# A change to a kernel

A Trainium2 kernel in Tile. Each change is traced through the code before it is run; then its result is given, and at the end why.

## The inputs

From the reference program:

~~~python
D_MODEL = 2048
BATCH = 1
SEQ = 256
DEPTH = 1
HEAD_DIM = 128
MIX_WIDTH = D_MODEL
MOBA_WIDTH = MIX_WIDTH // 2
MOBA_HEADS = MOBA_WIDTH // HEAD_DIM
MOBA_BLOCK = 256
MOBA_TOPK = 3
MOBA_QCHUNK = 32
DIFF_WIDTH = MIX_WIDTH - MOBA_WIDTH
DIFF_V_DIM = 2 * HEAD_DIM
DIFF_HEADS = DIFF_WIDTH // DIFF_V_DIM
DIFF_QK_DIM = HEAD_DIM
DIFF_QK_WIDTH = DIFF_HEADS * 2 * DIFF_QK_DIM
DIFF_QBLOCK = 128
IN_SIZES = (MOBA_WIDTH, MOBA_WIDTH, MOBA_WIDTH, DIFF_QK_WIDTH, DIFF_QK_WIDTH, DIFF_WIDTH)
IN_WIDTH = sum(IN_SIZES)
N_GROUPS = 4
EXPERTS_PER_GROUP = 8
N_EXPERTS = N_GROUPS * EXPERTS_PER_GROUP
EXPERT_TOPK = 2
D_EXPERT = D_MODEL // 4
RMS_EPS = 1e-6
ALIBI_MAX_BIAS = 8.0
kernel_name = "hymba_moba_diffattn_hmoe"
_drawn_inputs = setup_inputs
def setup_inputs(seed: int = 0) -> dict:
    key = jax.random.key(seed)
    ks = jax.random.split(key, 20)
    f32 = jnp.float32
    nrm = lambda k, shape, s: jax.random.normal(k, shape, f32) * s
    L = DEPTH
    return {
        "x": jax.random.normal(ks[0], (BATCH, SEQ, D_MODEL), f32),
        "norm_mix_w": 1.0 + nrm(ks[1], (L, D_MODEL), 0.02),
        "w_in": nrm(ks[2], (L, D_MODEL, IN_WIDTH), D_MODEL ** -0.5),
        "lambda_q1": nrm(ks[3], (L, DIFF_QK_DIM), 0.1),
        "lambda_k1": nrm(ks[4], (L, DIFF_QK_DIM), 0.1),
        "lambda_q2": nrm(ks[5], (L, DIFF_QK_DIM), 0.1),
        "lambda_k2": nrm(ks[6], (L, DIFF_QK_DIM), 0.1),
        "diff_subln_w": 1.0 + nrm(ks[7], (L, DIFF_V_DIM), 0.02),
        "w_out": nrm(ks[8], (L, MIX_WIDTH, D_MODEL), MIX_WIDTH ** -0.5),
        "norm_ffn_w": 1.0 + nrm(ks[9], (L, D_MODEL), 0.02),
        "w_router_group": nrm(ks[10], (L, D_MODEL, N_GROUPS), D_MODEL ** -0.5),
        "b_router_group": nrm(ks[11], (L, N_GROUPS), 0.01),
        "w_router_expert": nrm(ks[12], (L, D_MODEL, N_EXPERTS), D_MODEL ** -0.5),
        "b_router_expert": nrm(ks[13], (L, N_EXPERTS), 0.01),
        "w_gate": nrm(ks[14], (L, N_EXPERTS, D_MODEL, D_EXPERT), D_MODEL ** -0.5),
        "w_up": nrm(ks[15], (L, N_EXPERTS, D_MODEL, D_EXPERT), D_MODEL ** -0.5),
        "w_down": nrm(ks[16], (L, N_EXPERTS, D_EXPERT, D_MODEL), D_EXPERT ** -0.5),
        "norm_final_w": 1.0 + nrm(ks[17], (D_MODEL,), 0.02),
    }
def setup_inputs(seed=0):
    import zlib
    import numpy as np
    out = dict(_drawn_inputs(seed))
    spreads = {}
    factors = {'b_router_group': 8.0,
     'b_router_expert': 11.331,
     'norm_final_w': 22.642,
     'diff_subln_w': 3.133,
     'norm_ffn_w': 3.766}
    for name, (base, spread) in spreads.items():
        noise = np.random.default_rng([zlib.crc32(name.encode()), seed]).standard_normal(out[name].shape)
        drawn = base * np.exp(spread * noise) if base else spread * noise
        out[name] = __import__('jax').numpy.asarray(drawn.astype(out[name].dtype))
    for name, factor in factors.items():
        out[name] = (out[name] * factor).astype(out[name].dtype)
    return out
~~~

## The kernel

This version passes the check below. Parts that the changes do not touch are left out, as marked.

~~~python
from contextlib import ExitStack
import concourse.bass as bass
import concourse.tile as tile
from concourse import mybir
from concourse.bass import ds
from concourse.masks import make_identity
from concourse._compat import with_exitstack
F32 = mybir.dt.float32
F32R = mybir.dt.float32r
BF16 = mybir.dt.bfloat16
I32 = mybir.dt.int32
AF = mybir.ActivationFunctionType
ALU = mybir.AluOpType
AX = mybir.AxisListType
PSUM = bass.MemoryType.PSUM
P = 128
T = 256
NTT = T // P
D = 2048
NK = D // P
W_IN = 6144
CH = 512
NDC = D // CH
EPS = 1e-6
LAMBDA_INIT = 0.8 - 0.6
QSCALE = P ** -0.5
MASK = -1e30
NE = 32
NGRP = 4
EPG = 8
F = 512
NF = F // P
C = 32
EB = 4
NITEM = 16
N_RING = 12
QA, KA, VA, QB, KB, VB = (i * 1024 for i in range(6))
def row_broadcast(src, offset, n):
    return bass.AP(tensor=src.tensor, offset=src.offset + offset, ap=[[0, P], [1, n]])
@with_exitstack
def hybrid_trunk_kernel(ctx: ExitStack, tc: tile.TileContext, x, norm_mix_w, w_in, lambda_q1, lambda_k1,
                        lambda_q2, lambda_k2, diff_subln_w, w_out, norm_ffn_w, w_router_group,
                        b_router_group, w_router_expert, b_router_expert, w_gate, w_up, w_down,
                        norm_final_w, out):
    nc = tc.nc
    x, out, w_in, w_out = x[0], out[0], w_in[0], w_out[0]
    w_gate, w_up, w_down = w_gate[0], w_up[0], w_down[0]
    const = ctx.enter_context(tc.tile_pool(name="const", bufs=1))
    big = ctx.enter_context(tc.tile_pool(name="big", bufs=1))
    work = ctx.enter_context(tc.tile_pool(name="work", bufs=2))
    psum = ctx.enter_context(tc.tile_pool(name="psum", bufs=4, space=PSUM))
    uid = [0]
    def nm(s):
        uid[0] += 1
        return f"{s}_{uid[0]}"
    def ps(tag, shape):
        return psum.tile(shape, F32, tag=tag, name=nm("ps" + tag), bufs=4)
    def wt(tag, shape, dtype=F32, bufs=2):
        return work.tile(shape, dtype, tag=tag, name=nm(tag), bufs=bufs)
    def ring(shape, dtype=F32):
        return big.tile(shape, dtype, tag="ring", name=nm("ring"), bufs=N_RING)
    def ct(shape, name, dtype=F32):
        return const.tile(shape, dtype, name=name)
    def rsqrt(dst, v, tag):
        n = list(dst.shape)
        t = wt(tag, n, bufs=1)
        nc.vector.tensor_scalar(dst.bitcast(I32), v.bitcast(I32), -0.5, 1597463007.0, op0=ALU.mult, op1=ALU.add)
        for _ in range(3):
            nc.vector.tensor_mul(t, dst, dst)
            nc.vector.tensor_mul(t, t, v)
            nc.vector.tensor_scalar(t, t, -0.5, 1.5, op0=ALU.mult, op1=ALU.add)
            nc.vector.tensor_mul(dst, dst, t)
    xa = const.tile([P, NTT, D], F32, name="xa")
    x_v = x.rearrange("(a p) d -> p a d", p=P)
    def load_x(c):
        nc.sync.dma_start(xa[:, :, c * CH:(c + 1) * CH], x_v[:, :, c * CH:(c + 1) * CH])
    load_x(0)
    rows = wt("junk", [34, P], bufs=1)
    nc.scalar.dma_start(rows[0:16, :], norm_mix_w[0].rearrange("(k p) -> k p", p=P))
    nc.scalar.dma_start(rows[16:18, :], diff_subln_w[0].rearrange("(k p) -> k p", p=P))
    nc.scalar.dma_start(rows[18:34, :], norm_ffn_w[0].rearrange("(k p) -> k p", p=P))
    ident = ct([P, P], "ident")
    make_identity(nc, ident)
    cols = ct([P, 34], "cols")
    pc = ps("B", [P, 34])
    nc.tensor.transpose(pc, rows, ident[0:34, 0:34])
    nc.vector.tensor_copy(cols, pc)
    nmix, nsub, nffn = cols[:, 0:16], cols[:, 16:18], cols[:, 18:34]
    xh = [ring([P, 8, T], F32R) for _ in range(2)]
    xl = [ring([P, 8, T], F32R) for _ in range(2)]
    ssx = ct([P, NTT, NDC], "ssx")
    def x_chunk(c):
        for kp in range(2 * c, 2 * c + 2):
            pt = ps("B", [P, 2, T])
            for k in range(2):
                kt = 2 * kp + k
                for t in range(NTT):
                    nc.tensor.transpose(pt[:, k, t * P:(t + 1) * P], xa[:, t, kt * P:(kt + 1) * P], ident)
            for k in range(2):
                kt = 2 * kp + k
                h, l = xh[kt // 8][:, kt % 8, :], xl[kt // 8][:, kt % 8, :]
                nc.scalar.activation(h, pt[:, k, :], AF.Copy, scale=nmix[:, kt:kt + 1])
                nc.vector.scalar_tensor_tensor(l, pt[:, k, :], nmix[:, kt:kt + 1], h.bitcast(F32),
                                               op0=ALU.mult, op1=ALU.subtract)
    def x_stats(c):
        for t in range(NTT):
            junk = wt("junk", [P, CH], bufs=1)
            nc.scalar.activation(junk, xa[:, t, c * CH:(c + 1) * CH], AF.Square,
                                 accum_out=ssx[:, t, c:c + 1])
    def load_w(src, k0, c0, nk=4, parts=1):
        piece = ring([P, nk, CH])
        n = nk // parts
        for i in range(parts):
            nc.sync.dma_start(piece[:, i * n:(i + 1) * n, :],
                              src[(k0 + i * n) * P:(k0 + (i + 1) * n) * P, c0:c0 + CH]
                              .rearrange("(k p) c -> p k c", p=P))
        return piece
    def product(pts, lh, ll, piece, first, last):
        for kp in range(2):
            whl = wt("w8", [P, 2, 2, CH], F32R)
            wh, wl = whl[:, 0], whl[:, 1]
            w = piece[:, 2 * kp:2 * kp + 2, :]
            nc.scalar.activation(wh, w, AF.Copy)
            nc.vector.tensor_tensor(wl, w, wh.bitcast(F32), op=ALU.subtract)
            for k in range(2):
                kt = 2 * kp + k
                st, sp = first and kt == 0, last and kt == 3
                for t in range(NTT):
                    nc.tensor.matmul(pts[t], lh(kt, t), wh[:, k, :], start=st, stop=False)
                    nc.tensor.matmul(pts[t], lh(kt, t), wl[:, k, :], start=False, stop=False)
                    nc.tensor.matmul(pts[t], ll(kt, t), wh[:, k, :], start=False, stop=sp)
    def x_lhs(tiles, q):
        return lambda kt, t: tiles[(4 * q + kt) // 8][:, (4 * q + kt) % 8, t * P:(t + 1) * P]
    rstd = ct([P, NTT], "rstd")
    rstdq = ct([P, NTT], "rstdq")
    def make_rstd():
        v = wt("var", [P, NTT], bufs=1)
        nc.vector.tensor_reduce(v, ssx, axis=AX.X, op=ALU.add)
        nc.vector.tensor_scalar(v, v, 1.0 / D, EPS, op0=ALU.mult, op1=ALU.add)
        rsqrt(rstd, v, "rsq_a")
        nc.vector.tensor_scalar(rstdq, rstd, QSCALE, None, op0=ALU.mult)
    def project(col0, dst, scale, first=False):
        pts = [ps("A", [P, CH]) for _ in range(NTT)]
        for q in range(4):
            if first and q > 0:
                load_x(q)
            piece = load_w(w_in, 4 * q, col0, parts=2 if first and q == 0 else 1)
            if first:
                x_chunk(q)
            product(pts, x_lhs(xh, q), x_lhs(xl, q), piece, q == 0, q == 3)
        if first:
            for q in range(4):
                x_stats(q)
            make_rstd()
        for t in range(NTT):
            nc.scalar.activation(dst[:, t, :], pts[t], AF.Copy, scale=scale[:, t:t + 1])
    dist = ct([P, 3 * P], "dist")
    lam = ct([P, 1], "lam")
    def attention_consts():
        nc.gpsimd.iota(dist[:, 0:P], pattern=[[1, P]], base=0, channel_multiplier=-1,
                       allow_small_or_imprecise_dtypes=True)
        nc.gpsimd.iota(dist[:, P:3 * P], pattern=[[1, T]], base=-P, channel_multiplier=-1,
                       allow_small_or_imprecise_dtypes=True)
        nc.gpsimd.affine_select(dist[:, 0:P], dist[:, 0:P], pattern=[[-1, P]], compare_op=ALU.is_ge,
                                fill=MASK, base=0, channel_multiplier=1)
        nc.gpsimd.affine_select(dist[:, P:3 * P], dist[:, P:3 * P], pattern=[[-1, T]], compare_op=ALU.is_ge,
                                fill=MASK, base=P, channel_multiplier=1)
        lv = wt("junk", [P, 4, P], bufs=1)
        for i, v in enumerate((lambda_q1, lambda_q2, lambda_k1, lambda_k2)):
            nc.scalar.dma_start(lv[:, i, :], row_broadcast(v, 0, P))
        nc.vector.tensor_mul(lv[:, 0:2, :], lv[:, 0:2, :], lv[:, 2:4, :])
        ls = wt("lams", [P, 2], bufs=1)
        nc.vector.tensor_reduce(ls, lv[:, 0:2, :], axis=AX.X, op=ALU.add)
        nc.scalar.activation(ls, ls, AF.Exp)
        nc.vector.tensor_sub(lam, ls[:, 0:1], ls[:, 1:2])
        nc.vector.tensor_scalar(lam, lam, LAMBDA_INIT, None, op0=ALU.add)
    QT = (slice(0, P), slice(P, 3 * P))
    def bias_of(slope):
        b = wt("bias", [P, 3 * P])
        nc.gpsimd.tensor_scalar(b, dist, slope, None, op0=ALU.mult)
        return b
    def softmax(qk, c0, bias):
        pt = ps("B", [P, 2, T])
        for i in range(2):
# ... lines 185 to 188 left out
        sc = ps("B", [P, 3 * P])
# ... lines 190 to 192 left out
        mx = wt("smax", [P, NTT], bufs=4)
# ... lines 194 to 203 left out
    def transposed(pr):
        pt = ps("B", [P, 3, P])
        for i in range(3):
            nc.tensor.transpose(pt[:, i, :], pr[:, i * P:(i + 1) * P], ident)
        aT = wt("aT", [P, 3, P])
        nc.scalar.activation(aT, pt, AF.Copy)
        return aT
    def moba_head(qk, v, j, slope, mx, ft):
        pr, rs = softmax(qk, j * P, bias_of(slope))
        for t in range(NTT):
            nc.vector.tensor_scalar(pr[:, QT[t]], pr[:, QT[t]], rs[:, t:t + 1], None, op0=ALU.mult)
        aT = transposed(pr)
        po = ps("B", [P, T])
        nc.tensor.matmul(po, v[:, 0, j * P:(j + 1) * P], aT[:, 0:2, :].rearrange("p a t -> p (a t)"),
                         start=True, stop=False)
        nc.tensor.matmul(po[:, P:T], v[:, 1, j * P:(j + 1) * P], aT[:, 2, :], start=False, stop=True)
        nc.scalar.activation(mx[:, 0, ft, :], po, AF.Copy)
        nc.vector.tensor_tensor(mx[:, 1, ft, :], po, mx[:, 0, ft, :].bitcast(F32), op=ALU.subtract)
    def diff_head(qk, v, j, slope, mx, ft):
        bias = bias_of(slope)
        p1, r1 = softmax(qk, 2 * j * P, bias)
# ... lines 225 to 232 left out
        po = ps("B", [P, NTT, 2 * P])
# ... lines 234 to 247 left out
        pt = ps("B", [P, 2, T])
# ... lines 249 to 256 left out
    def projections(cq, ck, cv, first=False):
        qk = big.tile([P, 2, NTT, CH], F32, tag="qk", name=nm("qk"), bufs=2)
        v = big.tile([P, NTT, CH], F32, tag="v", name=nm("v"), bufs=2)
        project(cq, qk[:, 0], rstdq, first)
        project(ck, qk[:, 1], rstd)
        project(cv, v, rstd)
        return qk, v
    def attention(kind, half, qk, v):
        mx = big.tile([P, 2, 4, T], F32R, tag="mx", name=nm("mx"), bufs=3)
        if kind == "diff":
            for j in range(2):
                diff_head(qk, v, j, 2.0 ** (-2 * (2 * half + j + 1)), mx, 2 * j)
        else:
            for j in range(4):
                moba_head(qk, v, j, 2.0 ** (-(4 * half + j + 1)), mx, j)
        return mx
    def out_product(mx, ft0, done=None):
        for dc in range(NDC):
            pts = [ps("A", [P, CH]) for _ in range(NTT)]
            piece = load_w(w_out, ft0, dc * CH)
            product(pts, lambda kt, t: mx[:, 0, kt, t * P:(t + 1) * P],
                    lambda kt, t: mx[:, 1, kt, t * P:(t + 1) * P], piece, True, True)
            for t in range(NTT):
                xs = xa[:, t, dc * CH:(dc + 1) * CH]
                nc.vector.tensor_add(xs, xs, pts[t])
            if done is not None:
                done(dc)
    wrs = ct([P, NK, 36], "wrs")
    bias36 = ct([P, 36], "bias36")
    nfp = ct([P, NK], "nfp")
    iota1 = ct([P, P], "iota1")
    desc8 = ct([P, NE], "desc8")
    desc4 = ct([P, NGRP], "desc4")
    sel36 = ct([P, 36], "sel36")
    before = ct([P, P], "before", BF16)
    ones = ct([P, P], "ones", BF16)
    upto = ct([NE, NE], "upto")
    def router_consts():
        nc.gpsimd.dma_start(wrs[:, :, 0:4], w_router_group[0].rearrange("(k p) g -> p k g", p=P))
        nc.gpsimd.dma_start(wrs[:, :, 4:36], w_router_expert[0].rearrange("(k p) g -> p k g", p=P))
        nc.vector.tensor_tensor(wrs, wrs, nffn[:, :, None].to_broadcast([P, NK, 36]), op=ALU.mult)
        nc.gpsimd.dma_start(bias36[:, 0:4], row_broadcast(b_router_group, 0, 4))
        nc.gpsimd.dma_start(bias36[:, 4:36], row_broadcast(b_router_expert, 0, NE))
        nc.gpsimd.dma_start(nfp, norm_ffn_w[0].rearrange("(p k) -> p k", k=NK))
        kw = dict(allow_small_or_imprecise_dtypes=True)
        nc.gpsimd.iota(iota1, pattern=[[1, P]], base=1, channel_multiplier=0, **kw)
        nc.gpsimd.iota(desc8, pattern=[[0, NGRP], [-1, EPG]], base=EPG, channel_multiplier=0, **kw)
        nc.gpsimd.iota(desc4, pattern=[[-1, NGRP]], base=NGRP, channel_multiplier=0, **kw)
        nc.vector.tensor_add(sel36, ident[:, 0:36], ident[:, 64:100])
        nc.vector.memset(ones, 1.0)
        nc.gpsimd.affine_select(before, ones, pattern=[[1, P]], compare_op=ALU.is_gt, fill=0.0,
                                base=0, channel_multiplier=-1)
        ones_f = wt("ones_f", [NE, NE], bufs=1)
        nc.vector.memset(ones_f, 1.0)
        nc.gpsimd.affine_select(upto, ones_f, pattern=[[1, NE]], compare_op=ALU.is_ge, fill=0.0,
                                base=0, channel_multiplier=-1)
    ss2 = ct([P, NTT, NDC], "ss2")
    pl = [None]
    def router_chunk(dc):
        if dc == 0:
            pl[0] = ps("B", [P, T])
        for kp in range(2 * dc, 2 * dc + 2):
            pt = ps("B", [P, 2, T])
# ... lines 320 to 333 left out
    rstd2 = ct([P, NTT], "rstd2")
    hp = []
    comb = ct([P, NTT, NGRP, EPG], "comb")
    mask = ct([P, NTT, NGRP, EPG], "mask", BF16)
    posm = ct([P, NTT, NE], "posm")
    def bc(ap, shape):
        while len(ap.shape) < len(shape):
            ap = ap[..., None]
        return ap.to_broadcast(shape)
    def route():
        v = wt("var", [P, NTT], bufs=1)
        nc.vector.tensor_reduce(v, ss2, axis=AX.X, op=ALU.add)
        nc.vector.tensor_scalar(v, v, 1.0 / D, EPS, op0=ALU.mult, op1=ALU.add)
        rsqrt(rstd2, v, "rsq_a")
        lgT = wt("qkT", [P, T])
        nc.vector.memset(lgT, 0.0)
        for k in range(2):
            nc.vector.tensor_copy(lgT[64 * k:64 * k + 36, :], pl[0][64 * k:64 * k + 36, :])
        for t in range(NTT):
            h = big.tile([P, NK, P], F32, tag="mx", name=nm("hp"), bufs=3)
            nc.scalar.activation(h, xa[:, t, :].rearrange("t (p k) -> t k p", k=NK), AF.Copy,
                                 scale=rstd2[:, t:t + 1])
            hp.append(h)
        pg = ps("B", [P, NTT, 36])
        for t in range(NTT):
            nc.tensor.matmul(pg[:, t, :], lgT[:, t * P:(t + 1) * P], sel36, start=True, stop=True)
        lg = wt("lg", [P, NTT, 36], bufs=1)
        for t in range(NTT):
            nc.vector.scalar_tensor_tensor(lg[:, t, :], pg[:, t, :], rstd2[:, t:t + 1], bias36,
                                           op0=ALU.mult, op1=ALU.add)
        S4, S8 = [P, NTT, NGRP], [P, NTT, NGRP, EPG]
        def r4(name):
            return wt("r_" + name, S4, bufs=1)
        def r8(name):
            return wt("r_" + name, S8, bufs=1)
        d8 = desc8[:, None, :].to_broadcast([P, NTT, NE])
        def flat(ap):
            return ap.rearrange("p a g e -> p a (g e)")
        ex = wt("r_ex", [P, NTT, 2, NGRP], bufs=1)
        el = lg[:, :, 4:36].rearrange("p a (g e) -> p a g e", e=EPG)
        m1 = r4("m1")
        nc.vector.tensor_reduce(m1, el, axis=AX.X, op=ALU.max)
        es = r8("es")
        nc.vector.tensor_tensor(es, el, bc(m1, S8), op=ALU.subtract)
        oh1 = r8("oh1")
        nc.vector.scalar_tensor_tensor(flat(oh1), flat(es), 0.0, d8, op0=ALU.is_equal, op1=ALU.mult)
        q1 = r4("q1")
        nc.vector.tensor_reduce(q1, oh1, axis=AX.X, op=ALU.max)
        nc.vector.tensor_tensor(oh1, oh1, bc(q1, S8), op=ALU.is_equal)
        nc.vector.scalar_tensor_tensor(flat(es), flat(oh1), MASK, flat(es), op0=ALU.mult, op1=ALU.add)
        m2 = ex[:, :, 1, :]
        nc.vector.tensor_reduce(m2, es, axis=AX.X, op=ALU.max)
# ... lines 386 to 389 left out
        oh2 = r8("oh2")
        nc.vector.tensor_tensor(oh2, es, bc(m2, S8), op=ALU.is_equal)
        nc.vector.tensor_tensor(flat(oh2), flat(oh2), d8, op=ALU.mult)
        nc.vector.tensor_reduce(q1, oh2, axis=AX.X, op=ALU.max)
        nc.vector.tensor_tensor(oh2, oh2, bc(q1, S8), op=ALU.is_equal)
        ohg = r4("ohg")
        nc.vector.scalar_tensor_tensor(ohg, gs, 0.0, desc4[:, None, :].to_broadcast(S4),
                                       op0=ALU.is_equal, op1=ALU.mult)
        nc.vector.tensor_reduce(gm, ohg, axis=AX.X, op=ALU.max)
        nc.vector.tensor_tensor(ohg, ohg, bc(gm, S4), op=ALU.is_equal)
        both = r8("both")
        nc.vector.tensor_add(both, oh1, oh2)
        nc.vector.tensor_tensor(mask, both, bc(ohg, S8), op=ALU.mult)
        pp = ps("B", [P, NTT, NE])
        m_of = [mask[:, t].rearrange("p g e -> p (g e)") for t in range(NTT)]
        nc.tensor.matmul(pp[:, 0, :], before, m_of[0], start=True, stop=True)
        nc.tensor.matmul(pp[:, 1, :], ones, m_of[0], start=True, stop=False)
        nc.tensor.matmul(pp[:, 1, :], before, m_of[1], start=False, stop=True)
        nc.vector.scalar_tensor_tensor(posm, pp, 1.0, mask.rearrange("p a g e -> p a (g e)"),
                                       op0=ALU.add, op1=ALU.mult)
        nc.scalar.activation(ex, ex, AF.Exp)
        gsum = wt("r_gsum", [P, NTT], bufs=1)
        nc.vector.tensor_reduce(gsum, ex[:, :, 0, :], axis=AX.X, op=ALU.add)
        w1, w2 = r4("w1"), r4("w2")
        nc.vector.tensor_scalar(w1, ex[:, :, 1, :], 1.0, None, op0=ALU.add)
        nc.vector.tensor_tensor(w1, w1, bc(gsum, S4), op=ALU.mult)
        nc.vector.reciprocal(w1, w1)
        nc.vector.tensor_mul(w1, w1, ohg)
        nc.vector.tensor_mul(w2, w1, ex[:, :, 1, :])
        nc.vector.tensor_tensor(comb, oh1, bc(w1, S8), op=ALU.mult)
        nc.vector.tensor_tensor(oh2, oh2, bc(w2, S8), op=ALU.mult)
# ... lines 421 to 424 left out
    def overflow_table():
        pcn = ps("B", [NE, 1])
        for t in range(NTT):
            nc.tensor.matmul(pcn, mask[:, t].rearrange("p g e -> p (g e)"), ones[:, 0:1],
                             start=t == 0, stop=t == NTT - 1)
        n = wt("o_n", [NE, 1], bufs=1)
        nc.vector.tensor_copy(n, pcn)
        ext = wt("o_ext", [NE, 2], bufs=1)
        nc.vector.tensor_scalar(ext[:, 0:1], n, float(C), None, op0=ALU.is_gt)
        nc.vector.tensor_scalar(ext[:, 1:2], n, float(C + P), None, op0=ALU.is_gt)
        nc.vector.tensor_add(n, ext[:, 0:1], ext[:, 1:2])
        rhs = wt("o_rhs", [NE, 2, NE], bufs=1)
        nc.vector.tensor_copy(rhs[:, 0, :], upto)
        nc.vector.tensor_copy(rhs[:, 1, :], ident[0:NE, 0:NE])
        lhs = wt("bias", [NE, P])
        nc.vector.tensor_copy(lhs, n.to_broadcast([NE, P]))
        po = ps("B", [P, 2, NE])
        nc.tensor.matmul(po, lhs, rhs, start=True, stop=True)
        cum = wt("o_cum", [P, 2, NE], bufs=1)
        nc.vector.tensor_copy(cum, po)
        S = [P, NITEM, NE]
        idx = iota1[:, 0:NITEM]
        hit = wt("junk", S, bufs=1)
        nc.vector.tensor_tensor(hit, cum[:, 0:1, :].to_broadcast(S), bc(idx, S), op=ALU.is_lt)
        fe = wt("o_fe", [P, NITEM], bufs=1)
        nc.vector.tensor_reduce(fe, hit, axis=AX.X, op=ALU.add)
        nc.vector.tensor_scalar(fe, fe, float(NE - 1), None, op0=ALU.min)
        nc.vector.tensor_copy(item_e, fe[0:1, :])
        nc.vector.tensor_copy(nitem, cum[0:1, 0, NE - 1:NE])
        nc.vector.tensor_tensor(hit, hit, cum[:, 1:2, :].to_broadcast(S), op=ALU.mult)
        nc.vector.tensor_reduce(fe, hit, axis=AX.X, op=ALU.add)
        nc.vector.tensor_sub(fe, idx, fe)
        nc.vector.tensor_scalar(item_r, fe, -float(P), float(P - C), op0=ALU.mult, op1=ALU.add)
    def gather(sel):
        hT = big.tile([P, NK, P], F32, tag="qk", name=nm("hT"), bufs=2)
        for g in range(4):
            pt = ps("B", [P, 4, P])
            for k in range(4):
                for t in range(NTT):
                    nc.tensor.matmul(pt[:, k, :], hp[t][:, 4 * g + k, :], sel[:, t, :],
                                     start=t == 0, stop=t == NTT - 1)
            nc.vector.tensor_tensor(hT[:, 4 * g:4 * g + 4, :], pt, bc(nfp[:, 4 * g:4 * g + 4], [P, 4, P]),
                                    op=ALU.mult)
        return hT
    def scatter_matrix(sel, weight, wshape):
        sw = wt("prob", [P, NTT, P], bufs=3)
        nc.vector.tensor_tensor(sw.rearrange("p a (j s) -> p a j s", j=wshape[2]),
                                sel.rearrange("p a (j s) -> p a j s", j=wshape[2]), weight, op=ALU.mult)
        pt = ps("B", [P, T])
        for t in range(NTT):
            nc.tensor.transpose(pt[:, t * P:(t + 1) * P], sw[:, t, :], ident)
        swT = wt("aT", [P, T])
        nc.scalar.activation(swT, pt, AF.Copy)
        return swT
    def scatter(swT, y):
        for t in range(NTT):
            for dc in range(NDC):
                po = ps("A", [P, CH])
                nc.tensor.matmul(po, swT[:, t * P:(t + 1) * P], y[:, dc * CH:(dc + 1) * CH],
                                 start=True, stop=True)
                xs = xa[:, t, dc * CH:(dc + 1) * CH]
                nc.vector.tensor_add(xs, xs, po)
    def silu_mul(a, u, shape):
        e = wt("bias", shape)
        nc.scalar.activation(e, a, AF.Exp, scale=-1.0)
        nc.vector.tensor_scalar(e, e, 1.0, None, op0=ALU.add)
        nc.vector.reciprocal(e, e)
        act = wt("ob", shape)
        nc.vector.tensor_tensor(act, e, a, op=ALU.mult)
        nc.vector.tensor_tensor(act, act, u, op=ALU.mult)
        return act
    def gu_view(w, e):
        return w[e].rearrange("(p k) f -> p k f", k=NK)
    def d_view(e):
        return w_down[e].rearrange("(f p) d -> p f d", p=P)
    def load_expert(e):
        g, u = [], []
        for i in range(4):
            for lst, w in ((g, w_gate), (u, w_up)):
                piece = ring([P, 4, F])
                nc.sync.dma_start(piece, gu_view(w, e)[:, 4 * i:4 * i + 4, :])
                lst.append(piece)
        d = []
        for f in range(NF):
            piece = ring([P, D])
            nc.sync.dma_start(piece, d_view(e)[:, f, :])
            d.append(piece)
        return g, u, d
    def expert(hT, j, weights, y):
        g, u, d = weights
        H = F // 2
        pgu = ps("B", [P, H])
        for k in range(NK):
            for i, w in enumerate((g, u)):
                for h in range(2):
                    q = 32 * (2 * i + h)
                    nc.tensor.matmul(pgu[q:q + C, :], hT[:, k, j * C:(j + 1) * C],
                                     w[k // 4][:, k % 4, h * H:(h + 1) * H], start=k == 0, stop=k == NK - 1)
        gu = wt("qkT", [P, H])
        nc.scalar.activation(gu, pgu, AF.Copy)
        pt = ps("B", [P, 2, 4, C])
        for c in range(2):
            nc.tensor.transpose(pt[:, c], gu[:, c * P:(c + 1) * P], ident)
        act = silu_mul(pt[:, :, 0:2, :], pt[:, :, 2:4, :], [P, 2, 2, C])
        py = ps("B", [P, CH])
        for f in range(NF):
            for dc in range(NDC):
                nc.tensor.matmul(py[32 * dc:32 * dc + C, :], act[:, f % 2, f // 2, :],
                                 d[f][:, dc * CH:(dc + 1) * CH], start=f == 0, stop=f == NF - 1)
        for dc in range(NDC):
            dst = y[j * C:(j + 1) * C, dc * CH:(dc + 1) * CH]
            if dc % 2:
                nc.vector.tensor_copy(dst, py[32 * dc:32 * dc + C, :])
            else:
                nc.scalar.activation(dst, py[32 * dc:32 * dc + C, :], AF.Copy)
    def select(first_e):
        sel = wt("prob", [P, NTT, P], bufs=3)
        shape = [P, NTT, EB, C]
        nc.vector.tensor_tensor(sel.rearrange("p a (j s) -> p a j s", j=EB),
                                iota1[:, None, None, 0:C].to_broadcast(shape),
                                bc(posm[:, :, first_e:first_e + EB], shape), op=ALU.is_equal)
        return sel
    comb_f = comb.rearrange("p a g e -> p a (g e)")
    def expert_group(first_e, weights):
        shape = [P, NTT, EB, C]
        sel = select(first_e)
        hT = gather(sel)
        swT = scatter_matrix(sel, bc(comb_f[:, :, first_e:first_e + EB], shape), shape)
        y = wt("w8", [P, D])
        for j in range(EB):
            expert(hT, j, weights(first_e + j), y)
        scatter(swT, y)
    def overflow_item(i):
        e = nc.values_load(item_e[0:1, ds(i, 1)], min_val=0, max_val=NE - 1)
        pos = wt("o_pos", [P, NTT, 1], bufs=1)
        cw = wt("o_cw", [P, NTT, 1], bufs=1)
        sh = wt("o_sh", [P, 1], bufs=1)
        nc.vector.tensor_copy(pos, posm[:, :, ds(e, 1)])
        nc.vector.tensor_copy(cw, comb_f[:, :, ds(e, 1)])
        nc.vector.tensor_copy(sh, item_r[:, ds(i, 1)])
        nc.vector.tensor_scalar(pos, pos, sh, None, op0=ALU.add)
        sel = wt("prob", [P, NTT, P], bufs=3)
        shape = [P, NTT, 1, P]
        nc.vector.tensor_tensor(sel, iota1[:, None, :].to_broadcast([P, NTT, P]),
                                pos.to_broadcast([P, NTT, P]), op=ALU.is_equal)
        hT = gather(sel)
        swT = scatter_matrix(sel, bc(cw, shape), shape)
        pa, pu = ps("A", [P, F]), ps("A", [P, F])
        for q in range(4):
            for pt, w in ((pa, w_gate), (pu, w_up)):
                piece = ring([P, 4, F])
                nc.sync.dma_start(piece, w[ds(e, 1)].rearrange("o (p k) f -> p (o k) f", k=NK)[:, 4 * q:4 * q + 4, :])
                for k in range(4):
                    kt = 4 * q + k
                    nc.tensor.matmul(pt, hT[:, kt, :], piece[:, k, :], start=kt == 0, stop=kt == NK - 1)
        acts = []
        for pt in (pa, pu):
            s = big.tile([P, F], F32, tag="v", name=nm("s"), bufs=2)
            nc.scalar.activation(s, pt, AF.Copy)
            acts.append(s)
        pts = [ps("A", [P, NF, P]) for _ in range(2)]
        for s, pt in zip(acts, pts):
            for f in range(NF):
                nc.tensor.transpose(pt[:, f, :], s[:, f * P:(f + 1) * P], ident)
        sg = acts[0].rearrange("p (f s) -> p f s", f=NF)
        act = acts[1].rearrange("p (f s) -> p f s", f=NF)
        nc.scalar.activation(sg, pts[0], AF.Exp, scale=-1.0)
        nc.vector.tensor_scalar(sg, sg, 1.0, None, op0=ALU.add)
        nc.vector.reciprocal(sg, sg)
        nc.vector.tensor_tensor(act, sg, pts[0], op=ALU.mult)
        nc.vector.tensor_tensor(act, act, pts[1], op=ALU.mult)
        py = [ps("A", [P, CH]) for _ in range(NDC)]
        for f in range(NF):
            piece = ring([P, D])
            nc.sync.dma_start(piece, w_down[ds(e, 1)].rearrange("o (f p) d -> p (o f) d", p=P)[:, f, :])
            for dc in range(NDC):
                nc.tensor.matmul(py[dc], act[:, f, :], piece[:, dc * CH:(dc + 1) * CH],
                                 start=f == 0, stop=f == NF - 1)
        y = wt("w8", [P, D])
        for dc in range(NDC):
            nc.scalar.activation(y[:, dc * CH:(dc + 1) * CH], py[dc], AF.Copy)
        scatter(swT, y)
    ssf = ct([P, NTT, NDC], "ssf")
    def final_norm(wfin):
        for t in range(NTT):
            for dc in range(NDC):
                junk = wt("junk", [P, CH], bufs=1)
                nc.scalar.activation(junk, xa[:, t, dc * CH:(dc + 1) * CH], AF.Square,
                                     accum_out=ssf[:, t, dc:dc + 1])
            v = wt("varf", [P, 1])
            nc.vector.tensor_reduce(v, ssf[:, t, :], axis=AX.X, op=ALU.add)
            nc.vector.tensor_scalar(v, v, 1.0 / D, EPS, op0=ALU.mult, op1=ALU.add)
            r = wt("rstdf", [P, 1])
            rsqrt(r, v, "rsq_f")
            for dc in range(NDC):
                s = slice(dc * CH, (dc + 1) * CH)
                nc.vector.scalar_tensor_tensor(xa[:, t, s], xa[:, t, s], r, wfin[:, s],
                                               op0=ALU.mult, op1=ALU.mult)
                nc.sync.dma_start(out[t * P:(t + 1) * P, s], xa[:, t, s])
    qkv = projections(QB, KB, VB, first=True)
    attention_consts()
    router_consts()
    mx0 = attention("diff", 0, *qkv)
    qkv = projections(QB + CH, KB + CH, VB + CH)
    mx1 = attention("diff", 1, *qkv)
    out_product(mx0, 8)
    qkv = projections(QA, KA, VA)
    mx2 = attention("moba", 0, *qkv)
    out_product(mx1, 12)
    qkv = projections(QA + CH, KA + CH, VA + CH)
    mx3 = attention("moba", 1, *qkv)
    out_product(mx2, 0)
    out_product(mx3, 4, router_chunk)
    route()
    overflow_table()
    for e in range(0, NE - EB, EB):
        expert_group(e, load_expert)
    wfin = big.tile([P, D], F32, tag="mx", name="wfin", bufs=3)
    nc.gpsimd.dma_start(wfin, row_broadcast(norm_final_w, 0, D))
    expert_group(NE - EB, load_expert)
    n = nc.values_load(nitem, min_val=0, max_val=NITEM)
    with tc.For_i(0, n, 1) as i:
        overflow_item(i)
    final_norm(wfin)
_INS = ['x', 'norm_mix_w', 'w_in', 'lambda_q1', 'lambda_k1', 'lambda_q2', 'lambda_k2', 'diff_subln_w', 'w_out',
        'norm_ffn_w', 'w_router_group', 'b_router_group', 'w_router_expert', 'b_router_expert', 'w_gate', 'w_up',
        'w_down', 'norm_final_w']
_OUTS = [((1, 256, 2048), 'float32')]
def kernel(**inputs):
    import numpy as _np
    import concourse.bacc as _bacc
    import concourse.tile as _tile
    from concourse import mybir as _mybir
# ... lines 658 to 660 left out
    for name in _INS:
        a = _np.ascontiguousarray(inputs[name])
        arrays[f"in_{name}_dram"] = a
        args.append(nc.dram_tensor(f"in_{name}_dram", a.shape, _mybir.dt.from_np(a.dtype), kind="ExternalInput").ap())
    for i, (shape, dtype) in enumerate(_OUTS):
        dt = _mybir.dt.from_np(_np.dtype(dtype))
        args.append(nc.dram_tensor(f"out_{i}_dram", shape, dt, kind="ExternalOutput").ap())
    with _tile.TileContext(nc) as tc:
        hybrid_trunk_kernel(tc, *args)
    r = _run(nc, [arrays], core_ids=[0])
    got = tuple(r.results[0][f"out_{i}_dram"] for i in range(len(_OUTS)))
    return got[0]
~~~

## The check

Each version is built for the chip and then run in the instruction-level simulator with its race detector on. The run must end, and the outputs must be finite and agree with the reference within bounds. A version can fail by a data race, a semaphore race, a deadlock, NaN or inf, wrong values, a read of memory that it has not written, or a refusal by the build. The simulator fills memory that was never written with NaN and refuses most reads of bytes that still belong to an earlier tile. Tile gives a tile its slot at its first write; tiles of one tag take their slots in the order in which the code first writes them, while other ready work may be reordered; a deadlock over slots is found when the kernel is built.

## Change 1, to the kernel above

~~~diff
--- before.py
+++ after.py
@@ -1,3 +1,4 @@
+from collections import deque
 from contextlib import ExitStack
 import concourse.bass as bass
 import concourse.tile as tile
@@ -33,7 +34,8 @@
 C = 32
 EB = 4
 NITEM = 16
-N_RING = 12
+N_RING = 9
+N_LATE = 4
 QA, KA, VA, QB, KB, VB = (i * 1024 for i in range(6))
 def row_broadcast(src, offset, n):
     return bass.AP(tensor=src.tensor, offset=src.offset + offset, ap=[[0, P], [1, n]])
@@ -48,6 +50,7 @@
     const = ctx.enter_context(tc.tile_pool(name="const", bufs=1))
     big = ctx.enter_context(tc.tile_pool(name="big", bufs=1))
     work = ctx.enter_context(tc.tile_pool(name="work", bufs=2))
+    slot_pool = ctx.enter_context(tc.tile_pool(name="slots", bufs=1))
     psum = ctx.enter_context(tc.tile_pool(name="psum", bufs=4, space=PSUM))
     uid = [0]
     def nm(s):
@@ -57,8 +60,12 @@
         return psum.tile(shape, F32, tag=tag, name=nm("ps" + tag), bufs=4)
     def wt(tag, shape, dtype=F32, bufs=2):
         return work.tile(shape, dtype, tag=tag, name=nm(tag), bufs=bufs)
-    def ring(shape, dtype=F32):
-        return big.tile(shape, dtype, tag="ring", name=nm("ring"), bufs=N_RING)
+    slots = deque()
+    def add_slots(pool, n):
+        slots.extendleft(reversed([pool.tile([P, D], F32, name=nm("slot")) for _ in range(n)]))
+    def ring(k):
+        slots.append(slots.popleft())
+        return slots[-1].rearrange("p (k c) -> p k c", k=k)
     def ct(shape, name, dtype=F32):
         return const.tile(shape, dtype, name=name)
     def rsqrt(dst, v, tag):
@@ -70,24 +77,35 @@
             nc.vector.tensor_mul(t, t, v)
             nc.vector.tensor_scalar(t, t, -0.5, 1.5, op0=ALU.mult, op1=ALU.add)
             nc.vector.tensor_mul(dst, dst, t)
+    def load(dst, src):
+        tc.keep_in_program_order(nc.sync.dma_start(dst, src))
     xa = const.tile([P, NTT, D], F32, name="xa")
     x_v = x.rearrange("(a p) d -> p a d", p=P)
     def load_x(c):
-        nc.sync.dma_start(xa[:, :, c * CH:(c + 1) * CH], x_v[:, :, c * CH:(c + 1) * CH])
+        load(xa[:, :, c * CH:(c + 1) * CH], x_v[:, :, c * CH:(c + 1) * CH])
     load_x(0)
-    rows = wt("junk", [34, P], bufs=1)
-    nc.scalar.dma_start(rows[0:16, :], norm_mix_w[0].rearrange("(k p) -> k p", p=P))
-    nc.scalar.dma_start(rows[16:18, :], diff_subln_w[0].rearrange("(k p) -> k p", p=P))
-    nc.scalar.dma_start(rows[18:34, :], norm_ffn_w[0].rearrange("(k p) -> k p", p=P))
     ident = ct([P, P], "ident")
     make_identity(nc, ident)
-    cols = ct([P, 34], "cols")
-    pc = ps("B", [P, 34])
-    nc.tensor.transpose(pc, rows, ident[0:34, 0:34])
-    nc.vector.tensor_copy(cols, pc)
-    nmix, nsub, nffn = cols[:, 0:16], cols[:, 16:18], cols[:, 18:34]
-    xh = [ring([P, 8, T], F32R) for _ in range(2)]
-    xl = [ring([P, 8, T], F32R) for _ in range(2)]
+    ones_r = ct([P, P], "ones_r")
+    nc.vector.memset(ones_r, 1.0)
+    cols = ct([P, 2, 22], "cols")
+    def columns(i, vectors):
+        n = sum(v.shape[1] for v in vectors) // P
+        rows = wt("junk", [n, P], bufs=1)
+        r = 0
+        for v in vectors:
+            k = v.shape[1] // P
+            nc.scalar.dma_start(rows[r:r + k, :], v[0].rearrange("(k p) -> k p", p=P))
+            r += k
+        pc = ps("B", [P, n])
+        nc.tensor.transpose(pc, rows, ident[0:n, 0:n])
+        nc.vector.tensor_copy(cols[:, i, 0:n], pc)
+    columns(0, [norm_mix_w])
+    nmix, nffn, nsub = cols[:, 0, 0:16], cols[:, 1, 0:16], cols[:, 1, 16:18]
+    add_slots(slot_pool, N_RING)
+    x_scope = ExitStack()
+    x_pool = x_scope.enter_context(tc.tile_pool(name="xT", bufs=1))
+    xh, xl = ([x_pool.tile([P, 8, T], F32R, name=nm("xT")) for _ in range(2)] for _ in range(2))
     ssx = ct([P, NTT, NDC], "ssx")
     def x_chunk(c):
         for kp in range(2 * c, 2 * c + 2):
@@ -105,15 +123,15 @@
     def x_stats(c):
         for t in range(NTT):
             junk = wt("junk", [P, CH], bufs=1)
-            nc.scalar.activation(junk, xa[:, t, c * CH:(c + 1) * CH], AF.Square,
-                                 accum_out=ssx[:, t, c:c + 1])
+            tc.keep_in_program_order(
+                nc.scalar.activation(junk, xa[:, t, c * CH:(c + 1) * CH], AF.Square,
+                                     accum_out=ssx[:, t, c:c + 1]))
     def load_w(src, k0, c0, nk=4, parts=1):
-        piece = ring([P, nk, CH])
+        piece = ring(nk)
         n = nk // parts
         for i in range(parts):
-            nc.sync.dma_start(piece[:, i * n:(i + 1) * n, :],
-                              src[(k0 + i * n) * P:(k0 + (i + 1) * n) * P, c0:c0 + CH]
-                              .rearrange("(k p) c -> p k c", p=P))
+            load(piece[:, i * n:(i + 1) * n, :],
+                 src[(k0 + i * n) * P:(k0 + (i + 1) * n) * P, c0:c0 + CH].rearrange("(k p) c -> p k c", p=P))
         return piece
     def product(pts, lh, ll, piece, first, last):
         for kp in range(2):
@@ -165,13 +183,13 @@
                                 fill=MASK, base=0, channel_multiplier=1)
         nc.gpsimd.affine_select(dist[:, P:3 * P], dist[:, P:3 * P], pattern=[[-1, T]], compare_op=ALU.is_ge,
                                 fill=MASK, base=P, channel_multiplier=1)
-        lv = wt("junk", [P, 4, P], bufs=1)
-        for i, v in enumerate((lambda_q1, lambda_q2, lambda_k1, lambda_k2)):
-            nc.scalar.dma_start(lv[:, i, :], row_broadcast(v, 0, P))
-        nc.vector.tensor_mul(lv[:, 0:2, :], lv[:, 0:2, :], lv[:, 2:4, :])
+        columns(1, [norm_ffn_w, diff_subln_w, lambda_q1, lambda_q2, lambda_k1, lambda_k2])
+        lv = wt("lamv", [P, 2], bufs=1)
+        nc.vector.tensor_mul(lv, cols[:, 1, 18:20], cols[:, 1, 20:22])
+        pv = ps("B", [P, 2])
+        nc.tensor.matmul(pv, ones_r, lv, start=True, stop=True)
         ls = wt("lams", [P, 2], bufs=1)
-        nc.vector.tensor_reduce(ls, lv[:, 0:2, :], axis=AX.X, op=ALU.add)
-        nc.scalar.activation(ls, ls, AF.Exp)
+        nc.scalar.activation(ls, pv, AF.Exp)
         nc.vector.tensor_sub(lam, ls[:, 0:1], ls[:, 1:2])
         nc.vector.tensor_scalar(lam, lam, LAMBDA_INIT, None, op0=ALU.add)
     QT = (slice(0, P), slice(P, 3 * P))
@@ -262,7 +280,7 @@
         project(cv, v, rstd)
         return qk, v
     def attention(kind, half, qk, v):
-        mx = big.tile([P, 2, 4, T], F32R, tag="mx", name=nm("mx"), bufs=3)
+        mx = big.tile([P, 2, 4, T], F32R, tag="mx", name=nm("mx"), bufs=2)
         if kind == "diff":
             for j in range(2):
                 diff_head(qk, v, j, 2.0 ** (-2 * (2 * half + j + 1)), mx, 2 * j)
@@ -292,12 +310,12 @@
     ones = ct([P, P], "ones", BF16)
     upto = ct([NE, NE], "upto")
     def router_consts():
-        nc.gpsimd.dma_start(wrs[:, :, 0:4], w_router_group[0].rearrange("(k p) g -> p k g", p=P))
-        nc.gpsimd.dma_start(wrs[:, :, 4:36], w_router_expert[0].rearrange("(k p) g -> p k g", p=P))
-        nc.vector.tensor_tensor(wrs, wrs, nffn[:, :, None].to_broadcast([P, NK, 36]), op=ALU.mult)
-        nc.gpsimd.dma_start(bias36[:, 0:4], row_broadcast(b_router_group, 0, 4))
-        nc.gpsimd.dma_start(bias36[:, 4:36], row_broadcast(b_router_expert, 0, NE))
-        nc.gpsimd.dma_start(nfp, norm_ffn_w[0].rearrange("(p k) -> p k", k=NK))
+        load(wrs[:, :, 0:4], w_router_group[0].rearrange("(k p) g -> p k g", p=P))
+        load(wrs[:, :, 4:36], w_router_expert[0].rearrange("(k p) g -> p k g", p=P))
+        nc.gpsimd.tensor_tensor(wrs, wrs, nffn[:, :, None].to_broadcast([P, NK, 36]), op=ALU.mult)
+        load(bias36[:, 0:4], row_broadcast(b_router_group, 0, 4))
+        load(bias36[:, 4:36], row_broadcast(b_router_expert, 0, NE))
+        load(nfp, norm_ffn_w[0].rearrange("(p k) -> p k", k=NK))
         kw = dict(allow_small_or_imprecise_dtypes=True)
         nc.gpsimd.iota(iota1, pattern=[[1, P]], base=1, channel_multiplier=0, **kw)
         nc.gpsimd.iota(desc8, pattern=[[0, NGRP], [-1, EPG]], base=EPG, channel_multiplier=0, **kw)
@@ -350,10 +368,12 @@
         for k in range(2):
             nc.vector.tensor_copy(lgT[64 * k:64 * k + 36, :], pl[0][64 * k:64 * k + 36, :])
         for t in range(NTT):
-            h = big.tile([P, NK, P], F32, tag="mx", name=nm("hp"), bufs=3)
-            nc.scalar.activation(h, xa[:, t, :].rearrange("t (p k) -> t k p", k=NK), AF.Copy,
-                                 scale=rstd2[:, t:t + 1])
-            hp.append(h)
+            hp.append(big.tile([P, NK, P], F32, tag="mx", name=nm("hp"), bufs=2))
+        for g in range(4):
+            for t in range(NTT):
+                nc.scalar.activation(hp[t][:, 4 * g:4 * g + 4, :],
+                                     xa[:, t, :].rearrange("t (p k) -> t k p", k=NK)[:, 4 * g:4 * g + 4, :],
+                                     AF.Copy, scale=rstd2[:, t:t + 1])
         pg = ps("B", [P, NTT, 36])
         for t in range(NTT):
             nc.tensor.matmul(pg[:, t, :], lgT[:, t * P:(t + 1) * P], sel36, start=True, stop=True)
@@ -407,6 +427,11 @@
         nc.tensor.matmul(pp[:, 1, :], before, m_of[1], start=False, stop=True)
         nc.vector.scalar_tensor_tensor(posm, pp, 1.0, mask.rearrange("p a g e -> p a (g e)"),
                                        op0=ALU.add, op1=ALU.mult)
+        return ex, oh1, oh2, ohg
+    def route_weights(ex, oh1, oh2, ohg):
+        S4, S8 = [P, NTT, NGRP], [P, NTT, NGRP, EPG]
+        def r4(name):
+            return wt("r_" + name, S4, bufs=1)
         nc.scalar.activation(ex, ex, AF.Exp)
         gsum = wt("r_gsum", [P, NTT], bufs=1)
         nc.vector.tensor_reduce(gsum, ex[:, :, 0, :], axis=AX.X, op=ALU.add)
@@ -457,7 +482,7 @@
         nc.vector.tensor_scalar(item_r, fe, -float(P), float(P - C), op0=ALU.mult, op1=ALU.add)
     def gather(sel):
         hT = big.tile([P, NK, P], F32, tag="qk", name=nm("hT"), bufs=2)
-        for g in range(4):
+        def quarter(g):
             pt = ps("B", [P, 4, P])
             for k in range(4):
                 for t in range(NTT):
@@ -465,7 +490,7 @@
                                      start=t == 0, stop=t == NTT - 1)
             nc.vector.tensor_tensor(hT[:, 4 * g:4 * g + 4, :], pt, bc(nfp[:, 4 * g:4 * g + 4], [P, 4, P]),
                                     op=ALU.mult)
-        return hT
+        return hT, quarter
     def scatter_matrix(sel, weight, wshape):
         sw = wt("prob", [P, NTT, P], bufs=3)
         nc.vector.tensor_tensor(sw.rearrange("p a (j s) -> p a j s", j=wshape[2]),
@@ -497,24 +522,28 @@
         return w[e].rearrange("(p k) f -> p k f", k=NK)
     def d_view(e):
         return w_down[e].rearrange("(f p) d -> p f d", p=P)
-    def load_expert(e):
-        g, u = [], []
+    def load_expert(e, n_now=12):
+        parts, todo = ([], [], []), []
+        def one(lst, src):
+            piece = ring(src.shape[1])
+            load(piece, src)
+            lst.append(piece)
         for i in range(4):
-            for lst, w in ((g, w_gate), (u, w_up)):
-                piece = ring([P, 4, F])
-                nc.sync.dma_start(piece, gu_view(w, e)[:, 4 * i:4 * i + 4, :])
-                lst.append(piece)
-        d = []
+            for lst, w in ((parts[0], w_gate), (parts[1], w_up)):
+                todo.append((lst, gu_view(w, e)[:, 4 * i:4 * i + 4, :]))
         for f in range(NF):
-            piece = ring([P, D])
-            nc.sync.dma_start(piece, d_view(e)[:, f, :])
-            d.append(piece)
-        return g, u, d
-    def expert(hT, j, weights, y):
-        g, u, d = weights
+            todo.append((parts[2], d_view(e)[:, f:f + 1, :]))
+        for t in todo[:n_now]:
+            one(*t)
+        rest = todo[n_now:]
+        return parts if not rest else (*parts, lambda: [one(*t) for t in rest])
+    def expert_act(hT, j, weights, quarter=None):
+        g, u = weights[:2]
         H = F // 2
         pgu = ps("B", [P, H])
         for k in range(NK):
+            if quarter is not None and k % 4 == 0:
+                quarter(k // 4)
             for i, w in enumerate((g, u)):
                 for h in range(2):
                     q = 32 * (2 * i + h)
@@ -525,12 +554,18 @@
         pt = ps("B", [P, 2, 4, C])
         for c in range(2):
             nc.tensor.transpose(pt[:, c], gu[:, c * P:(c + 1) * P], ident)
-        act = silu_mul(pt[:, :, 0:2, :], pt[:, :, 2:4, :], [P, 2, 2, C])
+        return silu_mul(pt[:, :, 0:2, :], pt[:, :, 2:4, :], [P, 2, 2, C])
+    def expert_down(act, weights):
+        if len(weights) > 3:
+            weights[3]()
+        d = weights[2]
         py = ps("B", [P, CH])
         for f in range(NF):
             for dc in range(NDC):
                 nc.tensor.matmul(py[32 * dc:32 * dc + C, :], act[:, f % 2, f // 2, :],
-                                 d[f][:, dc * CH:(dc + 1) * CH], start=f == 0, stop=f == NF - 1)
+                                 d[f][:, 0, dc * CH:(dc + 1) * CH], start=f == 0, stop=f == NF - 1)
+        return py
+    def place(py, j, y):
         for dc in range(NDC):
             dst = y[j * C:(j + 1) * C, dc * CH:(dc + 1) * CH]
             if dc % 2:
@@ -545,14 +580,20 @@
                                 bc(posm[:, :, first_e:first_e + EB], shape), op=ALU.is_equal)
         return sel
     comb_f = comb.rearrange("p a g e -> p a (g e)")
-    def expert_group(first_e, weights):
+    def expert_group(first_e, loaded, after_first=None, last=False):
         shape = [P, NTT, EB, C]
         sel = select(first_e)
-        hT = gather(sel)
-        swT = scatter_matrix(sel, bc(comb_f[:, :, first_e:first_e + EB], shape), shape)
+        hT, quarter = gather(sel)
         y = wt("w8", [P, D])
+        swT = None
         for j in range(EB):
-            expert(hT, j, weights(first_e + j), y)
+            w = loaded.pop(first_e + j, None) or load_expert(first_e + j)
+            act = expert_act(hT, j, w, quarter if j == 0 else None)
+            if j == 0:
+                if after_first is not None:
+                    after_first()
+                swT = scatter_matrix(sel, bc(comb_f[:, :, first_e:first_e + EB], shape), shape)
+            place(expert_down(act, w), j, y)
         scatter(swT, y)
     def overflow_item(i):
         e = nc.values_load(item_e[0:1, ds(i, 1)], min_val=0, max_val=NE - 1)
@@ -567,13 +608,15 @@
         shape = [P, NTT, 1, P]
         nc.vector.tensor_tensor(sel, iota1[:, None, :].to_broadcast([P, NTT, P]),
                                 pos.to_broadcast([P, NTT, P]), op=ALU.is_equal)
-        hT = gather(sel)
+        hT, quarter = gather(sel)
+        for g in range(4):
+            quarter(g)
         swT = scatter_matrix(sel, bc(cw, shape), shape)
         pa, pu = ps("A", [P, F]), ps("A", [P, F])
         for q in range(4):
             for pt, w in ((pa, w_gate), (pu, w_up)):
-                piece = ring([P, 4, F])
-                nc.sync.dma_start(piece, w[ds(e, 1)].rearrange("o (p k) f -> p (o k) f", k=NK)[:, 4 * q:4 * q + 4, :])
+                piece = ring(4)
+                load(piece, w[ds(e, 1)].rearrange("o (p k) f -> p (o k) f", k=NK)[:, 4 * q:4 * q + 4, :])
                 for k in range(4):
                     kt = 4 * q + k
                     nc.tensor.matmul(pt, hT[:, kt, :], piece[:, k, :], start=kt == 0, stop=kt == NK - 1)
@@ -595,10 +638,10 @@
         nc.vector.tensor_tensor(act, act, pts[1], op=ALU.mult)
         py = [ps("A", [P, CH]) for _ in range(NDC)]
         for f in range(NF):
-            piece = ring([P, D])
-            nc.sync.dma_start(piece, w_down[ds(e, 1)].rearrange("o (f p) d -> p (o f) d", p=P)[:, f, :])
+            piece = ring(1)
+            load(piece, w_down[ds(e, 1)].rearrange("o (f p) d -> p (o f) d", p=P)[:, f:f + 1, :])
             for dc in range(NDC):
-                nc.tensor.matmul(py[dc], act[:, f, :], piece[:, dc * CH:(dc + 1) * CH],
+                nc.tensor.matmul(py[dc], act[:, f, :], piece[:, 0, dc * CH:(dc + 1) * CH],
                                  start=f == 0, stop=f == NF - 1)
         y = wt("w8", [P, D])
         for dc in range(NDC):
@@ -618,7 +661,7 @@
             rsqrt(r, v, "rsq_f")
             for dc in range(NDC):
                 s = slice(dc * CH, (dc + 1) * CH)
-                nc.vector.scalar_tensor_tensor(xa[:, t, s], xa[:, t, s], r, wfin[:, s],
+                nc.vector.scalar_tensor_tensor(xa[:, t, s], xa[:, t, s], r, wfin[dc // 2][:, (dc % 2) * CH:(dc % 2 + 1) * CH],
                                                op0=ALU.mult, op1=ALU.mult)
                 nc.sync.dma_start(out[t * P:(t + 1) * P, s], xa[:, t, s])
     qkv = projections(QB, KB, VB, first=True)
@@ -633,18 +676,32 @@
     out_product(mx1, 12)
     qkv = projections(QA + CH, KA + CH, VA + CH)
     mx3 = attention("moba", 1, *qkv)
+    x_scope.close()
+    late_pool = ctx.enter_context(tc.tile_pool(name="late", bufs=1))
+    add_slots(late_pool, N_LATE)
     out_product(mx2, 0)
     out_product(mx3, 4, router_chunk)
-    route()
-    overflow_table()
-    for e in range(0, NE - EB, EB):
-        expert_group(e, load_expert)
-    wfin = big.tile([P, D], F32, tag="mx", name="wfin", bufs=3)
-    nc.gpsimd.dma_start(wfin, row_broadcast(norm_final_w, 0, D))
-    expert_group(NE - EB, load_expert)
+    routed = route()
+    def after_first():
+        route_weights(*routed)
+        overflow_table()
+    expert_group(0, {}, after_first)
+    for e in range(EB, NE - EB, EB):
+        expert_group(e, {})
+    ahead = {NE - EB: load_expert(NE - EB, N_RING + N_LATE - 2)}
     n = nc.values_load(nitem, min_val=0, max_val=NITEM)
+    spare = [slots.popleft() for _ in range(2)]
+    kept = list(slots)
+    slots.clear()
+    slots.extend(spare)
     with tc.For_i(0, n, 1) as i:
         overflow_item(i)
+    slots.clear()
+    slots.extend(spare + kept)
+    wfin = [big.tile([P, D // 2], F32, tag="v", name=nm("wfin"), bufs=2) for _ in range(2)]
+    for i in range(2):
+        nc.gpsimd.dma_start(wfin[i], row_broadcast(norm_final_w, i * (D // 2), D // 2))
+    expert_group(NE - EB, ahead, last=True)
     final_norm(wfin)
 _INS = ['x', 'norm_mix_w', 'w_in', 'lambda_q1', 'lambda_k1', 'lambda_q2', 'lambda_k2', 'diff_subln_w', 'w_out',
         'norm_ffn_w', 'w_router_group', 'b_router_group', 'w_router_expert', 'b_router_expert', 'w_gate', 'w_up',
@@ -665,7 +722,7 @@
     for i, (shape, dtype) in enumerate(_OUTS):
         dt = _mybir.dt.from_np(_np.dtype(dtype))
         args.append(nc.dram_tensor(f"out_{i}_dram", shape, dt, kind="ExternalOutput").ap())
-    with _tile.TileContext(nc) as tc:
+    with _tile.TileContext(nc, schedule_with_timeline_sim=True) as tc:
         hybrid_trunk_kernel(tc, *args)
     r = _run(nc, [arrays], core_ids=[0])
     got = tuple(r.results[0][f"out_{i}_dram"] for i in range(len(_OUTS)))
~~~

### Trace

**Step 1. The diff in order.**
- Constants: `N_RING` 12→9, `N_LATE = 4`; new pool `slots`.
- `ring(k)`: rotates a deque of fixed [P, 2048] F32 tiles and returns a view.
- `load`: SP DMA wrapped in `keep_in_program_order`.
- `columns`, `cols` [P,2,22], `ones_r`; x transposes `xh`/`xl` in their own pool.
- `x_stats` activations kept in order; `load_w` uses `ring(nk)`.
- Lambda: vectors through `columns(1, …)`, product in `lamv`, sum on TensorE into `pv`.
- Tag `mx` 3→2; router constants on SP, `wrs` multiply on GpSimd.
- `hp` written in quarters; `route` split off `route_weights`.
- `gather` returns `quarter`; `load_expert` returns pieces and perhaps a deferred load; `expert` split in three.
- `expert_group` gains `after_first`; overflow and `wfin` reworked; main sequence reordered; new scheduling flag.

**Step 2. Space.** Ring was 12 × 8 KiB = 96 KiB, with `xh`/`xl` inside. Now it is 9 × 8 = 72, plus either the x pool (4 × [P,8,256]×4 B = 32) or the late pool (4 × 8 = 32): 104. `mx` falls from 24 to 16. 96+24 = 120 and 104+16 = 120. What remains is `ones_r` 512 B, `cols` 176 against 136, and `lamv` 8 B: under 1 KiB, and `late` replaces an equal area. The full total needs tiles in left-out softmax lines; growth is too small to pursue.

**Step 3. Columns and lambda.** `columns(0, [norm_mix_w])`: n = 2048//128 = 16, giving `cols[:, 0, 0:16]`, which is `nmix`. `columns(1, …)`: 16+2+1+1+1+1 = 22. Rows 0:16 are `norm_ffn_w`, 16:18 `diff_subln_w`, 18..21 q1, q2, k1, k2. So `nffn` and `nsub` match. `cols[:, 1, 18:20]` times `[20:22]` gives q1·k1 and q2·k2 per partition; `ones_r` transposed times `lv` sums 128 partitions into every row, equal to the old free-axis sum. `exp` reads PSUM on ScalarE, which is legal. `cols[:, 0, 16:22]` is never written; is it read? No printed slice reaches it. `ones_r` is written by its memset first.

Are `nffn`/`nsub` read before `columns(1)`? It sits in `attention_consts()`, called before `router_consts()` and before any `attention`. Inside the first projection only `nmix` is used.

**Step 4. `wrs` on GpSimd.** Both inputs and the output are SBUF; the Trainium skill bars GpSimd only from PSUM. The loads keep dtype, so SP suits them; `wrs[:, :, 4:36]` has 2048 runs over 16 engines, far below 65,535.

**Step 5. Fixed slots, early phase.** Deque of 9: load 1 uses slot 1, load 10 returns to slot 1. The write over readers of the first contents goes to the same tile, so the dependency is tracked (the casts in `product` read it earlier in the program). `load_w`: `ring(4)` views [P,4,512]; `first` with q = 0 uses parts=2, two halves of 2. Covers all.

`x_scope.close()` comes after the last `projections`, the last reader of `xh`/`xl`. `extendleft(reversed(...))` puts late slots 1–4 at the front in order, so `out_product(mx2, 0)` first writes them. Could this land on x data still being read? The pool was closed after those readers were issued, and Tile makes a tile's release depend on all accessors; the readers are earlier in program order, so no cycle forms with ordered loads.

**Step 6. `mx` with two buffers: a deadlock?** mx0, mx1 fill both. `out_product(mx0, 8)` precedes the first write of mx2, `out_product(mx1, 12)` precedes mx3. `out_product(mx2)` and `(mx3)` precede `hp[0]`, `hp[1]`, first written in that order at g = 0. `wfin` no longer needs this tag. Program order is feasible throughout.

**Step 7. First expert group.** `select` needs `posm`, written in `route`. In `expert_act`, at k = 0, `quarter(0)` fills hT columns 0..3, at k = 4 `quarter(1)`, at k = 12 `quarter(3)`; each read of `hT[:, k, …]` follows its quarter. Is tag B exhausted? `pgu` is held and one or more `pt` circulate through the other three of four slots; each `pt` is freed by its VectorE multiply. The quarter matmuls use other banks, so their `start` does not clear `pgu` bits: per the Trainium skill's PSUM page the clear covers the bank and quadrants written. The four `pgu` groups use quadrants 0, 32, 64, 96.

`after_first` writes `comb` before `scatter_matrix` reads it. `ex`, `oh1`, `oh2`, `ohg` are bufs=1 tags with no later tile of those tags in the printed lines. `act` ("ob") stays live over `overflow_table`, which uses no "ob"; its `lhs` takes one of two "bias". `route_weights` defines S4, S8, r4; the four left-out lines there (421–424) cannot be checked for other names, nor can the definitions of `item_e`, `item_r`, `nitem`.

**Step 8. Expert loads.** 8 pieces of [P,4,512], 4 of [P,1,2048]: `ring(src.shape[1])` gives k = 4 and 1, and `d[f][:, 0, …]` matches. 13 slots against 12 pieces per expert; expert 1's first piece uses slot 13, its second slot 1 of expert 0, whose gate matmuls are already in the program. Middle experts likewise.

**Step 9. Preload and overflow loop.** `load_expert(28, 13-2 = 11)`: 11 rotations leave the two unused slots in front; `spare` takes exactly those, `kept` the 11 filled. The loop body makes 8+4 = 12 loads, alternating two slots, returning to the start state; across iterations the default back edge is a full barrier. Can the body overwrite expert 28's data? No: the deque holds only `spare`. Afterwards `spare + kept`; `len(weights) > 3`, so `weights[3]()` fills the twelfth piece in spare[0] before `d[3]` is read. Expert 29 starts with spare[1], then kept[0], after expert 28's readers. With n = 0 the same holds.

**Step 10. Final weights.** `wfin` are two [P,1024] tiles of 4 KiB in "v", after the loop's `s` tiles. `wfin[dc // 2]` with `(dc % 2) * CH` selects columns 0, 512, 1024, 1536 correctly. `hp` stays live through group 28. Overflow adds into `xa` before group 28's; addition order changes rounding only.

**Step 11. Ordered instructions.** Kept SP loads follow program order, and every slot they need is freed by an earlier program instruction, including the loads inside the loop. The x statistics read `xa` before `out_product` changes it. How the builder treats kept instructions at a loop edge the Trainium skill does not say.

**Step 12. Weighing.** No fault was found. The riskiest access is the preloaded expert 28 held across a loop that loads through the same deque; `slots.extend(spare)` after `slots.clear()` closes it. The late pool over the x area is next, closed by `x_scope.close()` after the last reader. The forecast is a pass, with doubt left for the builder's handling of ordering and pools.

Verdict before the run: it passes the check (chance of passing: 85 in 100).

### Result

The version passed the check.

## Why change 1 passed

A near version deadlocked:

~~~text
DeadlockException: Deadlock detected!
Tile ring_1168_7327 (needed by I-7242, BassTileLoopBlock from kernel.py::681) is waiting for a slot of tag 'ring' of pool 'big' (bufs=13); only 11 of that tag's slots are held (by ring_1143_7206, ring_1144_7208, ring_1145_7210, ring_1146_7212, ring_1147_7214, ring_1148_7216, ring_1149_7218, ring_1150_7220, ring_1151_7222, ring_1152_7224, ring_1153_7226), but this control-flow block can't start until as many are free as its body uses.
If the tiles on a line above must be live at the same time, raise bufs= for their tag or give some of them another tag.
  line 707, in kernel: with _tile.TileContext(nc, schedule_with_timeline_sim=True) as tc:
~~~

From that version to this one (the hunks that bear on the fault; 8 others are left out):

~~~diff
--- before.py
+++ after.py
@@ -58,6 +61,10 @@
     def wt(tag, shape, dtype=F32, bufs=2):
         return work.tile(shape, dtype, tag=tag, name=nm(tag), bufs=bufs)
-    def ring(shape, dtype=F32):
-        return big.tile(shape, dtype, tag="ring", name=nm("ring"), bufs=N_RING)
+    slots = deque()
+    def add_slots(pool, n):
+        slots.extendleft(reversed([pool.tile([P, D], F32, name=nm("slot")) for _ in range(n)]))
+    def ring(k):
+        slots.append(slots.popleft())
+        return slots[-1].rearrange("p (k c) -> p k c", k=k)
     def ct(shape, name, dtype=F32):
         return const.tile(shape, dtype, name=name)
@@ -607,5 +616,5 @@
         for q in range(4):
             for pt, w in ((pa, w_gate), (pu, w_up)):
-                piece = ring([P, 4, F])
+                piece = ring(4)
                 load(piece, w[ds(e, 1)].rearrange("o (p k) f -> p (o k) f", k=NK)[:, 4 * q:4 * q + 4, :])
                 for k in range(4):
@@ -630,8 +639,8 @@
         py = [ps("A", [P, CH]) for _ in range(NDC)]
         for f in range(NF):
-            piece = ring([P, D])
-            load(piece, w_down[ds(e, 1)].rearrange("o (f p) d -> p (o f) d", p=P)[:, f, :])
+            piece = ring(1)
+            load(piece, w_down[ds(e, 1)].rearrange("o (f p) d -> p (o f) d", p=P)[:, f:f + 1, :])
             for dc in range(NDC):
-                nc.tensor.matmul(py[dc], act[:, f, :], piece[:, dc * CH:(dc + 1) * CH],
+                nc.tensor.matmul(py[dc], act[:, f, :], piece[:, 0, dc * CH:(dc + 1) * CH],
                                  start=f == 0, stop=f == NF - 1)
         y = wt("w8", [P, D])
@@ -677,8 +689,14 @@
     for e in range(EB, NE - EB, EB):
         expert_group(e, {})
-    ahead = {NE - EB: load_expert(NE - EB, N_RING - 2)}
+    ahead = {NE - EB: load_expert(NE - EB, N_RING + N_LATE - 2)}
     n = nc.values_load(nitem, min_val=0, max_val=NITEM)
+    spare = [slots.popleft() for _ in range(2)]
+    kept = list(slots)
+    slots.clear()
+    slots.extend(spare)
     with tc.For_i(0, n, 1) as i:
         overflow_item(i)
+    slots.clear()
+    slots.extend(spare + kept)
     wfin = [big.tile([P, D // 2], F32, tag="v", name=nm("wfin"), bufs=2) for _ in range(2)]
     for i in range(2):
~~~

The easiest break is the preload of expert 28 across the overflow loop: `load_expert(NE - EB, N_RING + N_LATE - 2)` fills 11 of 13 buffers, and their readers come only in `expert_group(NE - EB, ahead, last=True)`, after `For_i`.

In the near version `ring` called `big.tile(..., tag="ring", bufs=N_RING)`. Eleven tiles, `ring_1143_7206` to `ring_1153_7226`, were held and two slots were free, while `overflow_item` asks for 8 + 4 = 12 ring tiles. The message states the rule: the block "can't start until as many are free as its body uses". Reusing two slots inside the body would not help, and the eleven are released only by work behind the loop. The build found the cycle.

Here `ring(k)` allocates nothing. It does `slots.append(slots.popleft())` and returns a view of a tile made once by `add_slots`, so the body has no ring tile to wait for. Ordering falls to dependencies on the tiles themselves. `spare = [slots.popleft() for _ in range(2)]`, `slots.clear()` and `slots.extend(spare)` confine the body's 12 loads to the two tiles the preload left unused. Afterwards `slots.extend(spare + kept)` puts `spare[0]` first, so the twelfth piece lands there and not on a preloaded one.

On a chip. No chip run of this version is shown, and a pass in the simulator leaves that open.

The trace in hindsight. The forecast was right. Step 9 decided it: 11 rotations of 13, two spare tiles, 12 loads alternating over them, the twelfth piece in `spare[0]`. Step 9 asked only whether the body could overwrite expert 28's pieces. It did not reach the rule in the message, that in the near version the loop block could not start until as many `ring` slots were free as its body uses, nor that `ring(k)` no longer asks for a slot there; the reasons are therefore partial. The pass settles the doubts of step 11 about kept loads at the loop edge and of step 12 about pools, as far as the build and simulator go. Steps 2 and 7 leave the unprinted lines open, and say so.

To carry over. When tiles loaded before a Tile loop are read only after it, count per tag the slots the loop body uses, at most `bufs`, against the slots left at its start by the held tiles that the body does not use. Where the body instead reuses tiles allocated once, check that its rotation cannot reach the ones held.
